# Transformer layer: two gated FFNs around sparse and differential attention

A Trainium2 kernel in Tile, and a series of changes to it. Each change is traced through the code, then its result is given.

The kernel runs a gated feed-forward block, a mixing block and a second feed-forward block over 512 rows, kept as four `x_res` tiles of 128 rows. `Stream` brings weight chunks by DMA into four `raw` slots and splits each into a high and a low F32R half in six `ring` slots, and `mm3` sums three products so that the low halves count. The mixing block interleaves gated attention (compressed keys and two full causal branches, in `nsa_compressed` and `nsa_full`) with projections, and then differential attention in `diff` with the output projection, by way of `weave` and `merge`. In the mixing block PSUM is divided into tags `"p"`, `"s"`, `"t"` and `"v"` with 2, 3, 2 and 1 banks, and large SBUF tiles share 11 slots of tag `"A"`. Tile places all semaphores from the reads and writes of each tile, and a slot passes on when the last reader of its tile is done.

## The inputs

The reference program's inputs, by name, type and shape:

~~~text
x: float32 [1, 512, 1024]
ff1_norm_pre: float32 [1, 1024]
ff1_w_gate: float32 [1, 1024, 2816]
ff1_w_up: float32 [1, 1024, 2816]
ff1_w_down: float32 [1, 2816, 1024]
ff1_norm_post: float32 [1, 1024]
mix_norm_pre: float32 [1, 1024]
w_in: float32 [1, 1024, 2840]
lambda_q1: float32 [1, 64]
lambda_k1: float32 [1, 64]
lambda_q2: float32 [1, 64]
lambda_k2: float32 [1, 64]
diff_subln: float32 [1, 128]
cmp_pe_k: float32 [1, 32, 64]
cmp_k_w1: float32 [1, 2048, 256]
cmp_k_w2: float32 [1, 256, 64]
cmp_pe_v: float32 [1, 32, 64]
cmp_v_w1: float32 [1, 2048, 256]
cmp_v_w2: float32 [1, 256, 64]
w_out: float32 [1, 1024, 1024]
mix_norm_post: float32 [1, 1024]
ff2_norm_pre: float32 [1, 1024]
ff2_w_gate: float32 [1, 1024, 2816]
ff2_w_up: float32 [1, 1024, 2816]
ff2_w_down: float32 [1, 2816, 1024]
ff2_norm_post: float32 [1, 1024]
~~~

## The kernel

This version passes the check below.

~~~python
import math
from contextlib import ExitStack
import concourse.bass as bass
import concourse.tile as tile
from concourse import mybir
from concourse.masks import make_identity
from concourse._compat import with_exitstack
F32 = mybir.dt.float32
F32R = mybir.dt.float32r
BF16 = mybir.dt.bfloat16
AF = mybir.ActivationFunctionType
ALU = mybir.AluOpType
AX = mybir.AxisListType
P = 128
D = 1024
S = 512
KT = D // P
NT = S // P
DFF = 2816
NF = DFF // P
WIN = 2840
DH = 64
NH = 8
NG = 2
HG = 4
DIFF_H = 4
NCB = 31
CHID = 256
EPS = 1e-6
NEG = -1e30
LAMBDA_INIT = 0.8 - 0.6 * math.exp(0.0)
TAIL = 4
HEAD = 2
RING = 6
class Stream:
    def __init__(self, nc, raw, ring, ahead):
        self.nc, self.raw, self.ring, self.ahead = nc, raw, ring, ahead
        self.specs, self.made, self.taken = [], [], 0
    def add(self, src, a, b, pool=None, tag="ring", bufs=RING):
        self.specs.append((src, a, b, pool, tag, bufs))
    def _make(self):
        nc = self.nc
        i = len(self.made)
        src, a, b, pool, tag, bufs = self.specs[i]
        n = a * b
        raw = self.raw.tile([P, 1024], F32, name=f"raw{i}", tag="raw", bufs=4)
        rv = raw[:, :n].rearrange("p (a b) -> p a b", a=a)
        nc.sync.dma_start(rv, src)
        t = (pool or self.ring).tile([P, 2, 1024], F32R, name=f"wp{i}", tag=tag, bufs=bufs)
        nc.scalar.copy(t[:, 0, :n], raw[:, :n])
        nc.vector.tensor_sub(t[:, 1, :n], raw[:, :n], t.bitcast(F32)[:, 0, :n])
        self.made.append(tuple(t[:, j, :n].rearrange("p (a b) -> p a b", a=a) for j in range(2)))
    def prefetch(self, n):
        while len(self.made) < min(len(self.specs), n):
            self._make()
    def next(self):
        self.prefetch(self.taken + self.ahead)
        w = self.made[self.taken]
        self.made[self.taken] = None
        self.taken += 1
        return w
@with_exitstack
def layer(ctx: ExitStack, tc: tile.TileContext, io, out):
    nc = tc.nc
    cst = ctx.enter_context(tc.tile_pool(name="cst", bufs=1))
    sb = ctx.enter_context(tc.tile_pool(name="sb", bufs=1))
    ident = cst.tile([P, P], F32, name="ident")
    make_identity(nc, ident)
    identb = cst.tile([P, P], BF16, name="identb")
    nc.vector.tensor_copy(identb, ident)
    mhalf = cst.tile([P, 4], F32, name="mhalf")
    nc.vector.memset(mhalf, -0.5)
    def slot8(name, dtype=F32R):
        return sb.tile([P, 4, 512], dtype, name=name, tag="A", bufs=11)
    def slot4(name, shape, dtype=F32):
        return sb.tile(shape, dtype, name=name, tag="M", bufs=5)
    def slot2(name, shape, dtype=F32):
        return sb.tile(shape, dtype, name=name, tag="S", bufs=14)
    def small(name, shape, dtype=F32):
        return sb.tile(shape, dtype, name=name, tag="sm", bufs=24)
    x_res = []
    def gain(name, factor):
        g = slot4(name + "_g", [P, D])
        nc.sync.dma_start(g, bass.AP(tensor=io[name].tensor, offset=io[name].offset, ap=[[0, P], [1, D]]))
        nc.vector.tensor_scalar(g, g, factor, None, op0=ALU.mult)
        return g
    ws = Stream(nc, sb, sb, RING - 1)
    def add_ffn(f):
        for c in range(NF):
            for w in ("gate", "up"):
                ws.add(io[f"{f}_w_{w}"][0, :, c * P:(c + 1) * P].rearrange("(k p) f -> p k f", p=P), KT, P)
        for c in range(NF):
            ws.add(io[f"{f}_w_down"][0, c * P:(c + 1) * P, :].rearrange("p (a b) -> p a b", a=2), 2, 512)
    def add_in(c0, n):
        for j in range(4):
            ws.add(io["w_in"][0, 256 * j:256 * (j + 1), c0:c0 + n].rearrange("(k p) f -> p k f", p=P), 2, n)
    add_ffn("ff1")
    add_in(2048, 512)
    add_in(2560, 280)
    for w in "kv":
        for j in range(4):
            ws.add(io[f"cmp_{w}_w1"][0, 512 * j:512 * (j + 1), :].rearrange("(k p) f -> p k f", p=P), 4, CHID)
    for c0 in (1536, 512, 1024, 0):
        add_in(c0, 512)
    for k in (4, 5, 6, 7, 0, 1, 2, 3):
        ws.add(io["w_out"][0, k * P:(k + 1) * P, :].rearrange("p (a b) -> p a b", a=2), 2, 512)
    add_ffn("ff2")
    def rstd(ss, n, second=None):
        w = ss.shape[-1]
        ms = small("ms", [P, w])
        nc.vector.tensor_scalar(ms, ss, second if second is not None else 0.0, n * EPS, op0=ALU.add, op1=ALU.add)
        r = small("r", [P, w])
        nc.gpsimd.tensor_tensor(r, ms, mhalf[:, :w], op=ALU.pow)
        return r
    def split(hi, lo, src):
        nc.scalar.copy(hi, src)
        nc.vector.tensor_sub(lo, src, hi.bitcast(F32))
    def new_xT(name):
        return [[slot8(f"{name}{p}{j}") for j in range(2)] for p in "hl"]
    def prenorm(t, g, xT, bank):
        x = x_res[t]
        junk = slot2("junk", [P, D], BF16)
        ss = small("ss", [P, 1])
        nc.scalar.activation(junk, x, AF.Square, accum_out=ss)
        r = rstd(ss, D)
        xn = slot4("xn", [P, D])
        nc.vector.scalar_tensor_tensor(xn, x, r, g, op0=ALU.mult, op1=ALU.mult)
        def transposes():
            for j in range(2):
                ps = bank(f"xt{j}")
                for k in range(4):
                    nc.tensor.transpose(ps[:, k * P:(k + 1) * P], xn[:, (4 * j + k) * P:(4 * j + k + 1) * P], ident)
                sl = slice(t * P, (t + 1) * P)
                split(xT[0][j][:, :, sl], xT[1][j][:, :, sl], ps.rearrange("p (k q) -> p k q", k=4))
        return transposes
    def postnorm(t, y, g):
        x = x_res[t]
        ss = small("ss2", [P, 2])
        for j in range(2):
            junk = slot2("junk", [P, 512], BF16)
            nc.scalar.activation(junk, y[j], AF.Square, accum_out=ss[:, j:j + 1])
        r = rstd(ss[:, 0:1], D, ss[:, 1:2])
        for j in range(2):
            sl = slice(j * 512, (j + 1) * 512)
            tmp = slot2("tmp", [P, 512])
            nc.vector.scalar_tensor_tensor(tmp, y[j], r, g[:, sl], op0=ALU.mult, op1=ALU.mult)
            nc.vector.tensor_add(x[:, sl], x[:, sl], tmp)
    def mm3(ps, a, b, start, stop):
        nc.tensor.matmul(ps, a[0], b[0], start=start, stop=False)
        nc.tensor.matmul(ps, a[0], b[1], start=False, stop=False)
        nc.tensor.matmul(ps, a[1], b[0], start=False, stop=stop)
    def ffn(f, xT, bank, between, after):
        h = [slot8(f"{f}h{j}", F32) for j in range((NF + 3) // 4)]
        def hv(c):
            return h[c // 4][:, c % 4, :]
        def chunk(c, wg, wu, t0, t1):
            n = t1 - t0
            ps = []
            for w in (wg, wu):
                p = bank("gu")[:, :n]
                for k in range(KT):
                    mm3(p, (w[0][:, k, :], w[1][:, k, :]),
                        tuple(xT[s][k // 4][:, k % 4, t0:t1] for s in range(2)), k == 0, k == KT - 1)
                ps.append(p)
            sg = slot2("sg", [P, 512])
            nc.scalar.activation(sg[:, :n], ps[0], AF.Silu)
            nc.vector.tensor_mul(hv(c)[:, t0:t1], sg[:, :n], ps[1])
        w = [(ws.next(), ws.next()) for _ in range(HEAD)]
        for j in range(2):
            between(j)
            for c in range(HEAD):
                chunk(c, *w[c], j * S // 2, (j + 1) * S // 2)
        for c in range(HEAD, NF):
            chunk(c, ws.next(), ws.next(), 0, S)
        y = [[bank("y") for _ in range(2)] for _ in range(NT)]
        def split_h(c):
            hh, hl = slot2("hh", [P, S], F32R), slot2("hl", [P, S], F32R)
            split(hh, hl, hv(c))
            return hh, hl
        def down(c, t, a, w):
            sl = slice(t * P, (t + 1) * P)
            for s, r in ((0, 0), (0, 1), (1, 0)):
                for j in range(2):
                    nc.tensor.matmul(y[t][j], a[s][:, sl], w[r][:, j, :], start=c == 0 and s + r == 0,
                                     stop=c == NF - 1 and s == 1)
        for c in range(NF - TAIL):
            a, w = split_h(c), ws.next()
            for t in range(NT):
                down(c, t, a, w)
        aw = [(split_h(c), ws.next()) for c in range(NF - TAIL, NF)]
        for t in range(NT):
            for c in range(TAIL):
                down(NF - TAIL + c, t, *aw[c])
            after(t, y[t])
    for t in range(NT):
        x = sb.tile([P, D], F32, name=f"x{t}", tag="x", bufs=4)
        nc.sync.dma_start(x, io["x"][0, t * P:(t + 1) * P, :])
        x_res.append(x)
        if t == 0:
            g1 = gain("ff1_norm_pre", math.sqrt(D))
            ws.prefetch(2)
    trig = cst.tile([P, NT, 4, 8], F32, name="trig")
    cmask = cst.tile([P, NT, 33], F32, name="cmask")
    dmask = cst.tile([P, P], F32, name="dmask")
    with tc.tile_pool(name="ps1", bufs=1, space=bass.MemoryType.PSUM, reuse_waits="tile") as ps1:
        def bank1(name):
            return ps1.tile([P, 512], F32, name=name, tag="b", bufs=8)
        xT = new_xT("xa")
        todo = [prenorm(t, g1, xT, bank1) for t in range(NT)]
        def between(j):
            for f in todo[2 * j:2 * j + 2]:
                f()
        xTm = []
        turn = []
        def after1(t, y):
            if t == 0:
                xTm.append(new_xT("xb"))
                after1.g = (gain("ff1_norm_post", 0.5 * math.sqrt(D)), gain("mix_norm_pre", math.sqrt(D)))
            postnorm(t, y, after1.g[0])
            turn.append(prenorm(t, after1.g[1], xTm[0], lambda n: bt(n)))
            if t in (2, 3):
                turn.pop(0)()
        psm = []
        def bp(name):
            return bank1(name) if not psm else psm[0].tile([P, 512], F32, name=name, tag="p", bufs=2)
        def bs(name):
            return psm[0].tile([P, 512], F32, name=name, tag="s", bufs=3)
        def bt(name):
            return bank1(name) if not psm else psm[0].tile([P, 512], F32, name=name, tag="t", bufs=2)
        def by(name):
            return bs(name)
        def bv(name):
            return psm[0].tile([P, 512], F32, name=name, tag="v", bufs=1)
        ffn("ff1", xT, bank1, between, after1)
        xT = xTm[0]
    nc.sync.dma_start(trig, io["trig"].rearrange("(t p) a b -> p t a b", p=P))
    nc.sync.dma_start(cmask, io["cmask"].rearrange("(t p) c -> p t c", p=P))
    nc.sync.dma_start(dmask, io["dmask"])
    mp = ExitStack()
    psm.append(mp.enter_context(tc.tile_pool(name="psm", bufs=1, space=bass.MemoryType.PSUM, reuse_waits="tile")))
    dmb = cst.tile([P, P], BF16, name="dmb")
    nc.vector.tensor_copy(dmb, dmask)
    cmb = cst.tile([P, NT, HG, 32], BF16, name="cmb")
    nc.vector.tensor_copy(cmb, cmask[:, :, None, :32].to_broadcast([P, NT, HG, 32]))
    lamt = slot2("lamt", [P, 4, DH])
    for j, n in enumerate(("lambda_q1", "lambda_k1", "lambda_q2", "lambda_k2")):
        nc.sync.dma_start(lamt[:, j, :], bass.AP(tensor=io[n].tensor, offset=io[n].offset, ap=[[0, P], [1, DH]]))
    lp = slot2("lp", [P, 2, DH])
    nc.vector.tensor_mul(lp, lamt[:, 0::2, :], lamt[:, 1::2, :])
    ls = cst.tile([P, 2], F32, name="ls")
    nc.vector.tensor_reduce(ls, lp, axis=AX.X, op=ALU.add)
    le = cst.tile([P, 2], F32, name="le")
    nc.scalar.activation(le, ls, AF.Exp)
    nlam = cst.tile([P, 1], F32, name="nlam")
    nc.vector.tensor_sub(nlam, le[:, 1:2], le[:, 0:1])
    nc.vector.tensor_scalar(nlam, nlam, 1.0, -LAMBDA_INIT, op0=ALU.mult, op1=ALU.add)
    gsub = cst.tile([P, 2 * DH], F32, name="gsub")
    nc.sync.dma_start(gsub, bass.AP(tensor=io["diff_subln"].tensor, offset=io["diff_subln"].offset,
                                    ap=[[0, P], [1, 2 * DH]]))
    nc.vector.tensor_scalar(gsub, gsub, math.sqrt(2 * DH) * (1.0 - LAMBDA_INIT), None, op0=ALU.mult)
    def project_k(ps, t, w, n, j):
        for k in (2 * j, 2 * j + 1):
            sl = slice(t * P, (t + 1) * P)
            mm3(ps[:, :n], tuple(xT[s][k // 4][:, k % 4, sl] for s in range(2)),
                tuple(w[j][s][:, k % 2, :] for s in range(2)), k == 0, k == KT - 1)
    def project(t, w, n):
        ps = bp("pr")
        for j in range(4):
            project_k(ps, t, w, n, j)
        return ps
    def rope(dst, src, t, n, o):
        r = dst.shape[2]
        xr = src.rearrange("p (n d) -> p n d", d=DH)[:, :, :16].rearrange("p n (a b) -> p n a b", a=2)
        cs = slot2("cs", [P, 2, n, 2, 8])
        for j in range(2):
            nc.vector.tensor_mul(cs[:, j], xr, trig[:, t, o + j, None, None, :].to_broadcast([P, n, 2, 8]))
        def half(j, a):
            return cs[:, j, :, a, None, :].to_broadcast([P, n, r, 8])
        nc.vector.tensor_sub(dst[:, :, :, 0:8], half(0, 0), half(1, 1))
        nc.vector.tensor_add(dst[:, :, :, 8:16], half(0, 1), half(1, 0))
    def transposed(dup, j0, n):
        ps = bt("tp")
        for j in range(n):
            nc.tensor.transpose(ps[:, j * P:(j + 1) * P], dup[:, j0 + j].rearrange("p a b -> p (a b)"), ident)
        return ps[:, :n * P].rearrange("p (n q) -> p n q", n=n)
    def stacked(dst, ps):
        nc.scalar.copy(dst, ps)
        nc.vector.tensor_sub(dst[DH:], ps[DH:], dst.bitcast(F32)[DH:])
    kT = [slot4(f"kT{b}", [P, NG, S], F32R) for b in range(2)]
    vN = [[slot2(f"v{b}{p}", [P, NT, P], F32R) for p in "hl"] for b in range(2)]
    kc2 = slot4("kc2", [P, 4, 256])
    gates = cst.tile([P, NT, NH, 3], F32, name="gates")
    def keys(b, t, src):
        dup = slot2("kdup", [P, NG, 2, DH])
        nc.scalar.copy(dup, src.rearrange("p (n d) -> p n d", d=DH)[:, :, None, :].to_broadcast([P, NG, 2, DH]))
        rope(dup, src, t, NG, 0)
        return lambda: stacked(kT[b][:, :, t * P:(t + 1) * P], transposed(dup, 0, NG))
    def group_a(t, w):
        ps = project(t, w, 512)
        cd = slot2("cdup", [P, 4, 2, DH])
        nc.scalar.copy(cd, ps[:, :256].rearrange("p (n d) -> p n d", d=DH)[:, :, None, :].to_broadcast([P, 4, 2, DH]))
        kt = keys(0, t, ps[:, 256:384])
        split(vN[0][0][:, t, :], vN[0][1][:, t, :], ps[:, 384:512])
        def rest():
            pc = transposed(cd, 0, 4)
            us = slice(t * DH, (t + 1) * DH)
            nc.scalar.copy(kc2[:DH, :, us], pc[:DH, :, 0::2])
            nc.vector.tensor_copy(kc2[DH:, :, us], pc[DH:, :, 1::2])
            kt()
        return rest
    def group_b(t, w):
        ps = project(t, w, 280)
        kt = keys(1, t, ps[:, 0:128])
        split(vN[1][0][:, t, :], vN[1][1][:, t, :], ps[:, 128:256])
        gt = gates[:, t].rearrange("p h b -> p (h b)")
        nc.scalar.activation(gt, ps[:, 256:280], AF.Exp, scale=-1.0)
        nc.vector.tensor_scalar(gt, gt, 1.0, 1.0, op0=ALU.mult, op1=ALU.add)
        nc.vector.reciprocal(gt, gt)
        nc.vector.tensor_scalar(gates[:, t, :, 0], gates[:, t, :, 0], cmask[:, t, 32:33], None, op0=ALU.mult)
        return kt
    M = NG * NCB
    kcT = cst.tile([P, NG, 32], F32R, name="kcT")
    nc.vector.memset(kcT.bitcast(F32), 0.0)
    vc = [cst.tile([32, NG, DH], F32R, name=f"vc{p}") for p in "hl"]
    def windows(i, n):
        pe = cst.tile([P, 16], F32, name=f"pe{n}")
        a = io[f"cmp_pe_{n}"]
        nc.sync.dma_start(pe, bass.AP(tensor=a.tensor, offset=a.offset, ap=[[1, P], [P, 16]]))
        X = slot8(f"X{n}", F32R).rearrange("p a b -> p (a b)").rearrange("p (s r) -> p s r", s=2)
        xr = slot4(f"xr{n}", [P, 16, NG, NCB])
        for g in range(NG):
            base = kc2[:, 2 * i + g, :]
            win = bass.AP(tensor=base.tensor, offset=base.offset, ap=[base.ap[0], [1, 16], [8, NCB]])
            nc.vector.tensor_add(xr[:, :, g, :], win, pe[:, :, None].to_broadcast([P, 16, NCB]))
        split(X[:, 0, :16 * M], X[:, 1, :16 * M], xr.rearrange("p j g c -> p (j g c)"))
        return X
    def hidden(X):
        ps = bp("cm")
        for j in range(4):
            w = ws.next()
            for q in range(4):
                k = 4 * j + q
                mm3(ps[:M, :CHID], tuple(X[:, s, k * M:(k + 1) * M] for s in range(2)),
                    tuple(w[s][:, q, :] for s in range(2)), k == 0, k == 15)
        pre = slot2("pre", [M, CHID])
        nc.scalar.copy(pre, ps[:M, :CHID])
        u = slot2("gu", [M, CHID])
        nc.vector.tensor_mul(u, pre, pre)
        nc.vector.tensor_scalar(u, u, 0.044715, 1.0, op0=ALU.mult, op1=ALU.add)
        nc.vector.tensor_mul(u, u, pre)
        nc.scalar.activation(u, u, AF.Tanh, scale=math.sqrt(2.0 / math.pi))
        nc.vector.scalar_tensor_tensor(u, u, 1.0, pre, op0=ALU.add, op1=ALU.mult)
        return u
    def compressed(n, u):
        w2r = slot2("w2r", [P, 2, DH])
        nc.sync.dma_start(w2r, io[f"cmp_{n}_w2"][0].rearrange("(k p) d -> p k d", p=P))
        dup = 2 if n == "k" else 1
        w2 = [slot2("w2", [P, 2, dup, DH], F32R) for p in "hl"]
        split(w2[0], w2[1], w2r[:, :, None, :].to_broadcast([P, 2, dup, DH]))
        pt = bt("ht")
        for k in range(2):
            nc.tensor.transpose(pt[:, k * DH:k * DH + M], u[:, k * P:(k + 1) * P], ident[:M, :M])
        hT = [slot2(f"hT{p}", [P, 2, M], F32R) for p in "hl"]
        pv = pt[:, :2 * DH].rearrange("p (k m) -> p k m", k=2)[:, :, :M]
        nc.scalar.activation(hT[0], pv, AF.Copy, scale=0.5)
        nc.vector.scalar_tensor_tensor(hT[1], pv, 0.5, hT[0].bitcast(F32), op0=ALU.mult, op1=ALU.subtract)
        def rest():
            ps = bt("c2")
            if n == "k":
                for k in range(2):
                    mm3(ps[:, :M], tuple(w2[s][:, k].rearrange("p a d -> p (a d)") for s in range(2)),
                        tuple(hT[s][:, k, :] for s in range(2)), k == 0, k == 1)
                stacked(kcT[:, :, :NCB], ps[:, :M].rearrange("p (g c) -> p g c", g=NG))
            else:
                for g in range(NG):
                    for k in range(2):
                        mm3(ps[:NCB, g * DH:(g + 1) * DH],
                            tuple(hT[s][:, k, g * NCB:(g + 1) * NCB] for s in range(2)),
                            tuple(w2[s][:, k, 0, :] for s in range(2)), k == 0, k == 1)
                split(vc[0][:NCB], vc[1][:NCB], ps[:NCB, :P].rearrange("p (g d) -> p g d", g=NG))
        return rest
    qT, qd, dk, dv = {}, {}, [], []
    def doubled(src, t, scaled):
        dup = slot4("qdup", [P, NH, 2, DH])
        nc.scalar.activation(dup, src.rearrange("p (n d) -> p n d", d=DH)[:, :, None, :].to_broadcast([P, NH, 2, DH]),
                             AF.Copy, scale=0.125 if scaled else 1.0)
        rope(dup, src, t, NH, 2 if scaled else 0)
        return dup
    def queries_T(key):
        q = slot8("qT").rearrange("p a b -> p (a b)").rearrange("p (s h q) -> p s h q", s=2, h=NH)
        for j in range(2):
            split(q[:, 0, 4 * j:4 * j + 4, :], q[:, 1, 4 * j:4 * j + 4, :], transposed(qd[key], 4 * j, 4))
        qT[key] = q
    def scores(q, h, k, i):
        L = (i + 1) * P
        ps = bs("sc")
        nc.tensor.matmul(ps[:, :L], q[:, 0, h, :], k[:, :L], start=True, stop=False)
        nc.tensor.matmul(ps[:, :L], q[:, 1, h, :], k[:, :L], start=False, stop=False)
        nc.tensor.matmul(ps[:, L - P:L], identb, dmb, start=False, stop=True)
        return ps[:, :L]
    def exps(ps, i, total):
        L = (i + 1) * P
        nm = small("nm", [P, 1])
        nc.vector.tensor_reduce(nm, ps, axis=AX.X, op=ALU.max, negate=True)
        p = slot2("p", [P, S])
        nc.scalar.activation(p[:, :L], ps, AF.Exp, bias=nm, accum_out=total)
        return p
    oN = slot8("oN", F32)
    accs = {}
    def nsa_compressed(i, g):
        st = {}
        def s():
            q, gt = qT["n", i], gates[:, i, g * HG:(g + 1) * HG, :]
            sc = bs("sc")[:, :HG * 32].rearrange("p (h c) -> p h c", h=HG)
            for h in range(HG):
                for e in range(2):
                    nc.tensor.matmul(sc[:, h, :], q[:, e, g * HG + h, :], kcT[:, g, :], start=h + e == 0, stop=False)
            nc.tensor.matmul(sc, identb, cmb[:, i], start=False, stop=True)
            mx = small("mx", [P, HG])
            nc.vector.tensor_reduce(mx, sc, axis=AX.X, op=ALU.max)
            pc = st["p"] = slot2("pc", [P, HG, 32])
            nc.vector.tensor_sub(pc, sc, mx[:, :, None].to_broadcast([P, HG, 32]))
            nc.scalar.activation(pc, pc, AF.Exp)
            l = small("l", [P, HG])
            nc.vector.tensor_reduce(l, pc, axis=AX.X, op=ALU.add)
            cf = small("cf", [P, HG])
            nc.vector.reciprocal(cf, l)
            nc.vector.tensor_mul(cf, cf, gt[:, :, 0])
            nc.vector.tensor_mul(pc, pc, cf[:, :, None].to_broadcast([P, HG, 32]))
        def t():
            pt = bt("ct")[:32]
            for h in range(HG):
                nc.tensor.transpose(pt[:, h * P:(h + 1) * P], st["p"][:, h, :], ident)
            st["t"] = slot2("ch", [32, S], F32R), slot2("cl", [32, S], F32R)
            split(*st["t"], pt)
        def v():
            acc = accs[i, g] = bv("acc")
            mm3(acc[:DH], tuple(vc[e][:NCB, g, :] for e in range(2)), tuple(x[:NCB] for x in st["t"]), True, False)
        return [(0.9, s)], [(0.5, t), (0.65, v)]
    def nsa_full(i, g, b):
        st = {"p": []}
        L = (i + 1) * P
        def s(h):
            if h == 0:
                st["l"] = small("l", [P, HG])
            sc = scores(qT["n", i], g * HG + h, kT[b][:, g, :], i)
            st["p"].append(exps(sc, i, st["l"][:, h:h + 1]))
            if h == HG - 1:
                cf = small("cf", [P, HG])
                nc.vector.reciprocal(cf, st["l"])
                nc.vector.tensor_mul(cf, cf, gates[:, i, g * HG:(g + 1) * HG, 1 + b])
                for p, j in zip(st["p"], range(HG)):
                    nc.vector.tensor_scalar(p[:, :L], p[:, :L], cf[:, j:j + 1], None, op0=ALU.mult)
        def t(kb):
            pt = bt("pt")
            for h in range(HG):
                nc.tensor.transpose(pt[:, h * P:(h + 1) * P], st["p"][h][:, kb * P:(kb + 1) * P], ident)
            st["t", kb] = slot2("th", [P, S], F32R), slot2("tl", [P, S], F32R)
            split(*st["t", kb], pt)
        def v(kb):
            acc = accs[i, g]
            mm3(acc[:DH], tuple(vN[b][e][:, kb, g * DH:(g + 1) * DH] for e in range(2)), st["t", kb],
                False, b == 1 and kb == i)
            if b == 1 and kb == i:
                qs = slice(i * P, (i + 1) * P)
                av = acc[:DH].rearrange("p (a e q) -> p a e q", a=2, e=2)
                nc.scalar.copy(oN[:DH, 2 * g:2 * g + 2, qs], av[:, :, 0, :])
                nc.vector.tensor_copy(oN[DH:, 2 * g:2 * g + 2, qs], av[:, :, 1, :])
        first = [(0.06 + 0.107 * (i + 1), lambda h=h: s(h)) for h in range(HG)]
        second = [(0.45, lambda: t(0))]
        for kb in range(1, i + 1):
            second += [(0.45, lambda kb=kb: t(kb)), (0.65, lambda kb=kb: v(kb - 1))]
        return first, second + [(0.65, lambda: v(i))]
    oT = []
    od = {}
    def diff(i, h):
        st = {"p": []}
        L = (i + 1) * P
        def s(m):
            if m == 0:
                st["l"] = small("l", [P, 2])
                if h == 0:
                    od[i] = slot2("o", [P, DIFF_H, P])
            j = 2 * h + m
            sc = scores(qT["d", i], j, dk[j // 4][:, j % 4, :], i)
            st["p"].append(exps(sc, i, st["l"][:, m:m + 1]))
            if m == 1:
                p = st["p"]
                r = small("cf", [P, 2])
                nc.vector.reciprocal(r, st["l"])
                nc.vector.tensor_mul(r[:, 1:2], r[:, 1:2], nlam)
                nc.vector.tensor_scalar(p[0][:, :L], p[0][:, :L], r[:, 0:1], None, op0=ALU.mult)
                nc.vector.scalar_tensor_tensor(p[0][:, :L], p[1][:, :L], r[:, 1:2], p[0][:, :L],
                                               op0=ALU.mult, op1=ALU.add)
        def t():
            pt = bt("pt")
            for kb in range(i + 1):
                nc.tensor.transpose(pt[:, kb * P:(kb + 1) * P], st["p"][0][:, kb * P:(kb + 1) * P], ident)
            st["t"] = slot2("th", [P, S], F32R), slot2("tl", [P, S], F32R)
            split(st["t"][0][:, :L], st["t"][1][:, :L], pt[:, :L])
        def v():
            if h % 2 == 0:
                accs["d", i] = bv("acc").rearrange("p (h d) -> p h d", h=4)
            acc = accs["d", i][:, h % 2, :]
            th, tl = st["t"]
            vs = slice(h * P, (h + 1) * P)
            for kb in range(i + 1):
                ks = slice(kb * P, (kb + 1) * P)
                nc.tensor.matmul(acc, th[:, ks], dv[0][:, kb, vs], start=h % 2 == 0 and kb == 0, stop=False)
                nc.tensor.matmul(acc, th[:, ks], dv[1][:, kb, vs], start=False, stop=False)
                nc.tensor.matmul(acc, tl[:, ks], dv[0][:, kb, vs], start=False, stop=h % 2 == 1 and kb == i)
            if h % 2 == 1:
                nc.scalar.copy(od[i][:, h - 1:h + 1, :], accs["d", i][:, :2, :])
        first = [(0.06 + 0.107 * (i + 1), lambda m=m: s(m)) for m in range(2)]
        return first, [(0.11 * (i + 1), t), (0.32 * (i + 1), v)]
    def diff_norm(i):
        o = od[i]
        sq = slot2("sq", [P, DIFF_H, P])
        nc.scalar.activation(sq, o, AF.Square)
        ss = small("ss4", [P, DIFF_H])
        nc.vector.tensor_reduce(ss, sq, axis=AX.X, op=ALU.add)
        r = rstd(ss, 2 * DH)
        for h in range(DIFF_H):
            nc.vector.scalar_tensor_tensor(o[:, h, :], o[:, h, :], r[:, h:h + 1], gsub, op0=ALU.mult, op1=ALU.mult)
    def diff_T(i):
        if len(oT[0]) == 1:
            for s in range(2):
                oT[s].append(slot8(f"oD{s}"))
        pt = bt("ot")
        for h in range(DIFF_H):
            nc.tensor.transpose(pt[:, h * P:(h + 1) * P], od[i][:, h, :], ident)
        sl = slice(i * P, (i + 1) * P)
        split(oT[0][1][:, :, sl], oT[1][1][:, :, sl], pt.rearrange("p (h q) -> p h q", h=4))
    yn = []
    def out_proj(t, k0, w, done):
        sl = slice(t * P, (t + 1) * P)
        y = []
        def step(k):
            if not y:
                y.extend(bp("y") for _ in range(2))
            if not w[k]:
                w[k].append(ws.next())
            for s, r in ((0, 0), (0, 1), (1, 0)):
                for j in range(2):
                    nc.tensor.matmul(y[j], oT[s][k0][:, k, sl], w[k][0][r][:, j, :],
                                     start=k + s + r == 0, stop=k == 3 and s == 1)
            if k == 3:
                done(t, y)
        return [(1.3, lambda k=k: step(k)) for k in range(4)]
    def part(t, j):
        return yn[t // 2][:, 2 * (t % 2) + j, :]
    def keep(t, y):
        if t == 0:
            yn.extend(slot8(f"yn{j}", F32) for j in range(2))
        for j in range(2):
            nc.scalar.copy(part(t, j), y[j])
    xTf = []
    def after_mix(t, y):
        if t == 0:
            after_mix.g = (gain("mix_norm_post", math.sqrt(D)), gain("ff2_norm_pre", math.sqrt(D)))
            xTf.append(new_xT("xc"))
        for j in range(2):
            nc.vector.tensor_add(part(t, j), part(t, j), y[j])
        y = [part(t, j) for j in range(2)]
        postnorm(t, y, after_mix.g[0])
        turn.append(prenorm(t, after_mix.g[1], xTf[0], lambda n: bt(n)))
    def projection(get, t, n, then):
        st = {}
        def step(k):
            if k == 0:
                st["ps"] = bp("pr")
            project_k(st["ps"], t, get(), n, k)
            if k == 3:
                then(st["ps"])
        return [(1.3, lambda k=k: step(k)) for k in range(4)]
    def group(n, then):
        w = []
        def get():
            if not w:
                w.extend(ws.next() for _ in range(4))
            return w
        steps, late = [], None
        for t in range(NT):
            box = []
            p = projection(get, t, n, lambda ps, t=t, box=box: box.append(then(t, ps)))
            if late is not None:
                p.insert(2, late)
            steps += p
            late = (0.9, lambda box=box: box[0] and box[0]())
        return steps, late
    def weave(main, fill):
        tm, tf = sum(c for c, _ in main), sum(c for c, _ in fill)
        dm = df = 0.0
        fill = list(fill)
        for c, f in main:
            f()
            dm += c
            while fill and df * tm < dm * tf:
                df += fill[0][0]
                fill.pop(0)[1]()
        for _, f in fill:
            f()
    def merge(a, b):
        r = []
        ta, tb = sum(c for c, _ in a) or 1, sum(c for c, _ in b) or 1
        ia = ib = 0
        ca = cb = 0.0
        while ia < len(a) or ib < len(b):
            if ib >= len(b) or (ia < len(a) and ca / ta <= cb / tb):
                ca += a[ia][0]
                r.append(a[ia])
                ia += 1
            else:
                cb += b[ib][0]
                r.append(b[ib])
                ib += 1
        return r
    def run(steps):
        for _, f in steps:
            f()
    w = [ws.next() for _ in range(4)]
    late = []
    for t in range(NT):
        late.append(group_a(t, w))
        if t < 2:
            turn.pop(0)()
        if t:
            late.pop(0)()
    wb = [ws.next() for _ in range(4)]
    lb = [group_b(0, wb)]
    late.pop(0)()
    X = [windows(0, "k"), windows(1, "v")]
    for t in range(1, NT):
        lb.append(group_b(t, wb))
        lb.pop(0)()
    uk = hidden(X[0])
    lb.pop(0)()
    uv = hidden(X[1])
    ck = compressed("k", uk)
    def then_q(t, ps):
        qd["n", t] = doubled(ps, t, True)
    def then_dk(t, ps):
        if t == 0:
            dk.extend(slot8(f"dk{j}") for j in range(2))
        dup = doubled(ps, t, False)
        def rest():
            for j in range(2):
                stacked(dk[j][:, :, t * P:(t + 1) * P], transposed(dup, 4 * j, 4))
        return rest
    def then_dv(t, ps):
        if t == 0:
            dv.extend(slot8(f"dv{p}") for p in "hl")
        split(dv[0][:, t, :], dv[1][:, t, :], ps)
    dqn = []
    def then_dq(t, ps):
        if t == 0:
            dqn.append(slot8("dqn", F32))
        v = dqn[0][:, t, :].rearrange("p (n r d) -> p n r d", n=NH, r=1)
        nc.scalar.mul(v[:, :, 0, :], ps.rearrange("p (n d) -> p n d", d=DH), 0.125)
        rope(v, ps, t, NH, 2)
    def diff_dup(t):
        dup = slot4("qdup", [P, NH, 2, DH])
        v = dqn[0][:, t, :].rearrange("p (n d) -> p n d", d=DH)
        nc.scalar.copy(dup, v[:, :, None, :].to_broadcast([P, NH, 2, DH]))
        qd["d", t] = dup
    gq, _ = group(512, then_q)
    per = len(gq) // NT
    nq_steps = [gq[0:4], gq[4:9], gq[9:14], gq[14:19]]
    run(nq_steps[0])
    cv = compressed("v", uv)
    ck()
    run(nq_steps[1])
    cv()
    queries_T(("n", 0))
    fill = nq_steps[2] + nq_steps[3]
    for then in (then_dk, then_dv, then_dq):
        steps, tail = group(512, then)
        fill += steps + [tail]
    main, second = [], []
    for i in range(NT):
        units = [u for g in range(NG) for u in (nsa_compressed(i, g), nsa_full(i, g, 0), nsa_full(i, g, 1))]
        for n, (a, b) in enumerate(units):
            main += merge(a, second)
            second = b
            if n == len(units) - 2 and i + 1 < NT:
                main.append((0.9, lambda i=i: queries_T(("n", i + 1))))
    main += second
    weave(main, fill)
    diff_dup(0)
    queries_T(("d", 0))
    oT.extend([slot8(f"oN{s}")] for s in range(2))
    for j in range(4):
        split(oT[0][0][:, j], oT[1][0][:, j], oN[:, j])
    wn, wd = [[] for _ in range(4)], [[] for _ in range(4)]
    stages, second = [], []
    for i in range(NT):
        main = []
        for h in range(DIFF_H):
            a, b = diff(i, h)
            main += merge(a, second)
            second = b
            if h == 0:
                if i:
                    main.append((0, lambda i=i: diff_norm(i - 1)))
                if i + 1 < NT:
                    main.append((0, lambda i=i: diff_dup(i + 1)))
            if h == 2 and i + 1 < NT:
                main.append((0.9, lambda i=i: queries_T(("d", i + 1))))
        stages.append(main)
    weave(stages[0] + stages[1], [x for t in range(NT) for x in out_proj(t, 0, wn, keep)])
    diff_T(0)
    weave(stages[2], out_proj(0, 1, wd, after_mix))
    diff_T(1)
    third = out_proj(1, 1, wd, after_mix)
    weave(stages[3], third[:2] + [(0.9, lambda: turn.pop(0)())] + third[2:])
    diff_T(2)
    run(second)
    third = out_proj(2, 1, wd, after_mix)
    run(third[:2])
    turn.pop(0)()
    run(third[2:])
    diff_norm(3)
    turn.pop(0)()
    diff_T(3)
    run(out_proj(3, 1, wd, after_mix))
    mp.close()
    with tc.tile_pool(name="ps2", bufs=1, space=bass.MemoryType.PSUM, reuse_waits="tile") as ps2:
        def bank2(name):
            return ps2.tile([P, 512], F32, name=name, tag="b", bufs=8)
        def after2(t, y):
            if t == 0:
                after2.g = gain("ff2_norm_post", 0.5 * math.sqrt(D))
            postnorm(t, y, after2.g)
            nc.sync.dma_start(out[0, t * P:(t + 1) * P, :], x_res[t])
        def between2(j):
            if j:
                turn.pop(0)()
        def bt(name):
            return bank2(name)
        ffn("ff2", xTf[0], bank2, between2, after2)
_INS = ["x", "ff1_norm_pre", "ff1_w_gate", "ff1_w_up", "ff1_w_down", "ff1_norm_post", "mix_norm_pre", "w_in",
        "lambda_q1", "lambda_k1", "lambda_q2", "lambda_k2", "diff_subln", "cmp_pe_k", "cmp_k_w1", "cmp_k_w2",
        "cmp_pe_v", "cmp_v_w1", "cmp_v_w2", "w_out", "mix_norm_post", "ff2_norm_pre", "ff2_w_gate", "ff2_w_up",
        "ff2_w_down", "ff2_norm_post"]
def _constants(np):
    f = np.float32
    inv = f(500000.0) ** (-np.arange(0, 16, 2, dtype=f) / f(16))
    ang = np.arange(S, dtype=f)[:, None] * inv[None, :]
    cos, sin = np.cos(ang), np.sin(ang)
    trig = np.stack([cos, sin, cos * f(0.125), sin * f(0.125)], axis=1).astype(f)
    t = np.arange(S)[:, None]
    c = np.arange(32)[None, :]
    valid = (16 * c + 31 <= t) & (c < NCB)
    cmask = np.concatenate([np.where(valid, f(0), f(NEG)), (t >= 31).astype(f)], axis=1).astype(f)
    i = np.arange(P)
    dmask = np.where(i[None, :] <= i[:, None], f(0), f(NEG)).astype(f)
    return {"trig": trig, "cmask": cmask, "dmask": dmask}
def kernel(**inputs):
    import numpy as np
    import concourse.bacc as bacc
    from concourse.bass_utils import run_bass_kernel_spmd
    nc = bacc.Bacc("TRN2", target_bir_lowering=False, num_devices=1, dynamic_dma_scratch_size=1024)
    arrays = {n: np.ascontiguousarray(inputs[n]) for n in _INS}
    arrays.update(_constants(np))
    io = {n: nc.dram_tensor(n, a.shape, F32, kind="ExternalInput").ap() for n, a in arrays.items()}
    out = nc.dram_tensor("out", (1, S, D), F32, kind="ExternalOutput").ap()
    with tile.TileContext(nc) as tc:
        layer(tc, io, out)
    r = run_bass_kernel_spmd(nc, [arrays], core_ids=[0])
    return r.results[0]["out"]
~~~

## The check

Each version is built for the chip and then run in the instruction-level simulator with its race detector on. The run must end, and the outputs must be finite and agree with the reference within bounds. A version can fail by a data race (a PSUM bank conflict among them), a semaphore race, a deadlock, NaN or inf, wrong values, a read of memory that it has not written, or a refusal by the build. The simulator fills memory that was never written with NaN and refuses most reads of bytes that still belong to an earlier tile. Tile gives a tile its slot at its first write; tiles of one tag take their slots in the order in which the code first writes them, while other ready work may be reordered; a deadlock over slots is found when the kernel is built.

## Change 1, to the kernel above

~~~diff
--- before.py
+++ after.py
@@ -559,9 +559,6 @@
         if t == 0:
             after_mix.g = (gain("mix_norm_post", math.sqrt(D)), gain("ff2_norm_pre", math.sqrt(D)))
             xTf.append(new_xT("xc"))
-        for j in range(2):
-            nc.vector.tensor_add(part(t, j), part(t, j), y[j])
-        y = [part(t, j) for j in range(2)]
         postnorm(t, y, after_mix.g[0])
         turn.append(prenorm(t, after_mix.g[1], xTf[0], lambda n: bt(n)))
     def projection(get, t, n, then):
~~~

The change removes from `after_mix` the loop that adds `y[j]` into `part(t, j)` and the rebinding of `y`, so `postnorm` receives the PSUM tiles of `out_proj` directly. Two things are to be checked: whether the `y` given to `postnorm` holds the contributions of both halves of `oT`, and whether those tag `"p"` tiles stay held until the last read in `postnorm`.

The loop `for k in (4, 5, 6, 7, 0, 1, 2, 3):` streams `w_out` so that the first four chunks land in `wn` and the last four in `wd`. `out_proj(t, 0, wn, keep)` multiplies `oT[s][0]`, the split of `oN`, by rows 512 to 1023, and `keep` copies both sums into `part(t, j)`. `out_proj(t, 1, wd, after_mix)` takes new `bp("y")` tiles, opens them with `start=k + s + r == 0` and reads `oT[s][1]` against rows 0 to 511. A start matmul overwrites its outputs (the Trainium skill, "PSUM — Partial Sum Buffer"). So `y` holds the differential half alone, and the other half stays in `yn`.

Tag `"p"` has two slots, one per `y[j]`. In `postnorm` the `Square` activation and the `scalar_tensor_tensor` read both tiles, and the next `bp` tile waits for those reads. The tiles stay held.

`postnorm` therefore takes both its sum of squares and its numerator from one of two summands. Every `x_res[t]` receives a wrong update, which the second feed-forward block carries into `out`.

Verdict: it gives wrong values.

Result: the version gave wrong values.

~~~text
output 0 (1, 512, 1024): relative error 2.118e-01 (under 2e-2 is asked for); farthest at (0, 0, 691): -2.019073486328125 for 1.0700808763504028
~~~

## Change 2, to the kernel above

~~~diff
--- before.py
+++ after.py
@@ -486,12 +486,11 @@
             st["p"].append(exps(sc, i, st["l"][:, m:m + 1]))
             if m == 1:
                 p = st["p"]
-                r = small("cf", [P, 2])
+                r = st["r"] = small("cf", [P, 2])
                 nc.vector.reciprocal(r, st["l"])
-                nc.vector.tensor_mul(r[:, 1:2], r[:, 1:2], nlam)
-                nc.vector.tensor_scalar(p[0][:, :L], p[0][:, :L], r[:, 0:1], None, op0=ALU.mult)
-                nc.vector.scalar_tensor_tensor(p[0][:, :L], p[1][:, :L], r[:, 1:2], p[0][:, :L],
-                                               op0=ALU.mult, op1=ALU.add)
+                c = small("c", [P, 1])
+                nc.vector.scalar_tensor_tensor(c, r[:, 1:2], nlam, st["l"][:, 0:1], op0=ALU.mult, op1=ALU.mult)
+                nc.vector.scalar_tensor_tensor(p[0][:, :L], p[1][:, :L], c, p[0][:, :L], op0=ALU.mult, op1=ALU.add)
         def t():
             pt = bt("pt")
             for kb in range(i + 1):
@@ -499,18 +498,15 @@
             st["t"] = slot2("th", [P, S], F32R), slot2("tl", [P, S], F32R)
             split(st["t"][0][:, :L], st["t"][1][:, :L], pt[:, :L])
         def v():
-            if h % 2 == 0:
-                accs["d", i] = bv("acc").rearrange("p (h d) -> p h d", h=4)
-            acc = accs["d", i][:, h % 2, :]
+            acc = bv("acc")[:, :P]
             th, tl = st["t"]
             vs = slice(h * P, (h + 1) * P)
             for kb in range(i + 1):
                 ks = slice(kb * P, (kb + 1) * P)
-                nc.tensor.matmul(acc, th[:, ks], dv[0][:, kb, vs], start=h % 2 == 0 and kb == 0, stop=False)
+                nc.tensor.matmul(acc, th[:, ks], dv[0][:, kb, vs], start=kb == 0, stop=False)
                 nc.tensor.matmul(acc, th[:, ks], dv[1][:, kb, vs], start=False, stop=False)
-                nc.tensor.matmul(acc, tl[:, ks], dv[0][:, kb, vs], start=False, stop=h % 2 == 1 and kb == i)
-            if h % 2 == 1:
-                nc.scalar.copy(od[i][:, h - 1:h + 1, :], accs["d", i][:, :2, :])
+                nc.tensor.matmul(acc, tl[:, ks], dv[0][:, kb, vs], start=False, stop=kb == i)
+            nc.scalar.activation(od[i][:, h, :], acc, AF.Copy, scale=st["r"][:, 0:1])
         first = [(0.06 + 0.107 * (i + 1), lambda m=m: s(m)) for m in range(2)]
         return first, [(0.11 * (i + 1), t), (0.32 * (i + 1), v)]
     def diff_norm(i):
~~~

In `diff` the change combines unnormalised `p` tiles through a new scalar `c`, gives each head its own `acc`, and applies `st["r"][:, 0:1]` at evacuation. Two things are to be checked: whether scaling `p[0] + c * p[1]` by `r[:, 0:1]` equals the earlier weighted difference, and whether `st["r"]` keeps its tag `"sm"` slot until `v` reads it without blocking later `small` tiles.

`r` is the reciprocal of `st["l"]`, so `r[:, 0:1]` is 1/l0 and `r[:, 1:2]` is 1/l1. The new line makes `c` = (1/l1) · `nlam` · l0. Scaling `p[0] + c * p[1]` by 1/l0 gives `p[0]`/l0 + `nlam` · `p[1]`/l1, which is the weighted difference. The factor may come after the matmuls, because `acc` has queries on its partitions, and so has `r`. Each `acc` opens with `start=kb == 0` in the single `"v"` bank, and the `AF.Copy` activation empties it before the next head's first matmul takes it.

Tag `"sm"` has 24 slots. `v` of head h is merged with the scores of head h + 1. Between the write of `r` and that `v`, the code can first write `c`, three tiles of `diff_norm`, two of the next head (`l` and one `nm`, since `merge` puts `v` before the second score step) and six of one `after_mix`: 12 tiles at most. With `r` itself that is 13, so the later `small` tiles find slots, and `v` waits on none of them.

Verdict: it passes the check.

Result: the version passed the check.

## Change 3, to the kernel above

~~~diff
--- before.py
+++ after.py
@@ -36,19 +36,19 @@
     def __init__(self, nc, raw, ring, ahead):
         self.nc, self.raw, self.ring, self.ahead = nc, raw, ring, ahead
         self.specs, self.made, self.taken = [], [], 0
-    def add(self, src, a, b, pool=None, tag="ring", bufs=RING):
-        self.specs.append((src, a, b, pool, tag, bufs))
+    def add(self, src, a, b, eng=None):
+        self.specs.append((src, a, b, eng or self.nc.vector))
     def _make(self):
         nc = self.nc
         i = len(self.made)
-        src, a, b, pool, tag, bufs = self.specs[i]
+        src, a, b, eng = self.specs[i]
         n = a * b
         raw = self.raw.tile([P, 1024], F32, name=f"raw{i}", tag="raw", bufs=4)
         rv = raw[:, :n].rearrange("p (a b) -> p a b", a=a)
         nc.sync.dma_start(rv, src)
-        t = (pool or self.ring).tile([P, 2, 1024], F32R, name=f"wp{i}", tag=tag, bufs=bufs)
+        t = self.ring.tile([P, 2, 1024], F32R, name=f"wp{i}", tag="ring", bufs=RING)
         nc.scalar.copy(t[:, 0, :n], raw[:, :n])
-        nc.vector.tensor_sub(t[:, 1, :n], raw[:, :n], t.bitcast(F32)[:, 0, :n])
+        eng.tensor_sub(t[:, 1, :n], raw[:, :n], t.bitcast(F32)[:, 0, :n])
         self.made.append(tuple(t[:, j, :n].rearrange("p (a b) -> p a b", a=a) for j in range(2)))
     def prefetch(self, n):
         while len(self.made) < min(len(self.specs), n):
@@ -93,7 +93,8 @@
             ws.add(io[f"{f}_w_down"][0, c * P:(c + 1) * P, :].rearrange("p (a b) -> p a b", a=2), 2, 512)
     def add_in(c0, n):
         for j in range(4):
-            ws.add(io["w_in"][0, 256 * j:256 * (j + 1), c0:c0 + n].rearrange("(k p) f -> p k f", p=P), 2, n)
+            ws.add(io["w_in"][0, 256 * j:256 * (j + 1), c0:c0 + n].rearrange("(k p) f -> p k f", p=P), 2, n,
+                   nc.gpsimd)
     add_ffn("ff1")
     add_in(2048, 512)
     add_in(2560, 280)
~~~

The change replaces the pool, tag and bufs arguments of `Stream.add` with an engine, and moves the low-half `tensor_sub` of the `w_in` chunks to `nc.gpsimd`. Two things are to be checked: whether all operands of that subtraction lie where `nc.gpsimd` can reach them, and whether the `ring` and `raw` slots can still be handed on while `rstd` shares that engine.

The subtraction reads `raw[:, :n]` and `t.bitcast(F32)[:, 0, :n]` and writes `t[:, 1, :n]`. `raw` and `t` both come from the pool `sb`, so all three operands are in SBUF, on the same 128 partitions. `nc.gpsimd` reaches SBUF and computes ordinary elementwise work in fp32 (the Trainium skill, "GPSIMD Engine Reference"), so the low half keeps its value. Every printed `ws.add` passes a source and two sizes, and the tile still uses `tag="ring", bufs=RING`.

The `ff1` specs are chunks 0 to 65, and taking chunk 65 makes chunks up to 69. `aw` holds 62 to 65 and chunks 66 and 67 fill the six `ring` slots, so the `nc.scalar.copy` of 68 waits until `down` for `t` = 3 has read chunk 62. Its subtraction follows that copy. The `pow` in `rstd`, called through `after1` in this span, reads `ms` and `mhalf`, and nothing of chunk 68, so it can go ahead as ready work. Chunks 68 and 69 hold two of four `raw` slots meanwhile; every slot is handed on.

Verdict: it passes the check.

Result: the version passed the check.

## Change 4, on top of change 3

~~~diff
--- before.py
+++ after.py
@@ -100,11 +100,12 @@
     add_in(2560, 280)
     for w in "kv":
         for j in range(4):
-            ws.add(io[f"cmp_{w}_w1"][0, 512 * j:512 * (j + 1), :].rearrange("(k p) f -> p k f", p=P), 4, CHID)
+            ws.add(io[f"cmp_{w}_w1"][0, 512 * j:512 * (j + 1), :].rearrange("(k p) f -> p k f", p=P), 4, CHID,
+                   nc.gpsimd)
     for c0 in (1536, 512, 1024, 0):
         add_in(c0, 512)
     for k in (4, 5, 6, 7, 0, 1, 2, 3):
-        ws.add(io["w_out"][0, k * P:(k + 1) * P, :].rearrange("p (a b) -> p a b", a=2), 2, 512)
+        ws.add(io["w_out"][0, k * P:(k + 1) * P, :].rearrange("p (a b) -> p a b", a=2), 2, 512, nc.gpsimd)
     add_ffn("ff2")
     def rstd(ss, n, second=None):
         w = ss.shape[-1]
~~~

The change also passes `nc.gpsimd` for the `cmp_k_w1`, `cmp_v_w1` and `w_out` chunks, so their low halves are computed there. Two things are to be checked: whether the matmuls in `hidden` and `out_proj` read each `wp` tile only after its `nc.gpsimd` write, and whether these subtractions and the `pow` in `rstd` admit an order that frees every `ring` slot.

`_make` stores in `self.made` two views of one tile `t`: index 0 written by `nc.scalar.copy`, index 1 by `eng.tensor_sub`. `hidden` passes `w[s][:, q, :]` for both values of `s` to `mm3`, and `out_proj` reads `w[k][0][r][:, j, :]` for `r` 0 and 1. Tile sees these as reads of what `nc.gpsimd` wrote and makes the matmul wait on that instruction. It completes once all eight cores have landed their writes (the Trainium skill, "GPSIMD Engine Reference"), so the low half is whole when read.

The `cmp` chunks are 74 to 81. Chunks 76 and 77 wait for the last reads of 70 and 71, in `group_b(3, ...)`, whose `xT` rests on the `pow` calls of `after1`, earlier in the code. The `w_out` chunks are 98 to 105. `wn` keeps 98 to 101, chunks 102 and 103 fill the ring, and 104 and 105 wait for `out_proj(3, 0, wn, keep)`, which needs `oT[s][0]` and `"p"` tiles emptied by copies. The `pow` of `diff_norm(0)` reads `ms` and `mhalf`, so it fits on either side. Every slot comes free.

Verdict: it passes the check.

Result: the version passed the check.

## Change 5, to the kernel above

~~~diff
--- before.py
+++ after.py
@@ -103,7 +103,8 @@
     for c0 in (1536, 512, 1024, 0):
         add_in(c0, 512)
     for k in (4, 5, 6, 7, 0, 1, 2, 3):
-        ws.add(io["w_out"][0, k * P:(k + 1) * P, :].rearrange("p (a b) -> p a b", a=2), 2, 512)
+        tag = {} if k not in (2, 3) else dict(tag="A", bufs=11)
+        ws.add(io["w_out"][0, k * P:(k + 1) * P, :].rearrange("p (a b) -> p a b", a=2), 2, 512, **tag)
     add_ffn("ff2")
     def rstd(ss, n, second=None):
         w = ss.shape[-1]
~~~

The change places the `w_out` chunks for `k` 2 and 3 in tag `"A"` with 11 buffers instead of tag `"ring"`. Two things are to be checked: whether the 11 `"A"` slots let `yn`, `oD`, `qT` and `xc` be first written without waiting on work behind them, and whether the `"t"` PSUM tiles of `prenorm` and `diff` can always drain while those chunks are held.

A `wp` tile, `[P, 2, 1024]`, takes 8 KiB per partition, as a `slot8` tile does, so tag `"A"` stays 11 slots of that size. Chunks 104 and 105, two `dk`, two `dv`, `dqn`, two `oN{s}`, `yn[0]` and one `qT` fill it. Each next `qT` needs the previous one's head 3 scores; for the third, `yn[1]` takes that slot and `out_proj(3, 0, wn, keep)` then frees both `oN{s}`. The second `oD` gets the slot of `dqn` after `diff_dup(3)`. None of these readers needs the waiting tile, so they run ahead as ready work.

The tight point is `turn.pop(0)()` in `stages[3]`: two each of `dk`, `dv`, `yn`, `oD` and chunks, plus `qT`, make 11, and `xt0`, `xt1` hold both `"t"` slots. Head 1's scores free `dk[0]`. The last three scores, one of head 2 and two of head 3, fit the three `"s"` slots and free `qT` and `dk[1]`. Three `xc` tiles are written, `xt0` drains, `t` of heads 1 and 2 runs, and `after_mix` for `t` = 1 frees `yn[0]` for the fourth.

Verdict: it passes the check.

Result: the version passed the check.

## Change 6, on top of change 4

~~~diff
--- before.py
+++ after.py
@@ -105,7 +105,7 @@
     for c0 in (1536, 512, 1024, 0):
         add_in(c0, 512)
     for k in (4, 5, 6, 7, 0, 1, 2, 3):
-        ws.add(io["w_out"][0, k * P:(k + 1) * P, :].rearrange("p (a b) -> p a b", a=2), 2, 512, nc.gpsimd)
+        ws.add(io["w_out"][0, k * P:(k + 1) * P, :].rearrange("p (a b) -> p a b", a=2), 2, 512)
     add_ffn("ff2")
     def rstd(ss, n, second=None):
         w = ss.shape[-1]
~~~

The change drops the `nc.gpsimd` argument from the `w_out` chunks, so their low halves are subtracted on the default engine, while the `w_in` and `cmp` chunks keep `nc.gpsimd`. Two things are to be checked: whether `eng or self.nc.vector` gives every `w_out` spec a valid engine, and whether `raw` and `ring` slots passing between chunks of different engines are reused only after their last reader.

The `w_out` call now passes a source, 2 and 512, so `eng` is `None` and `self.specs.append((src, a, b, eng or self.nc.vector))` stores `nc.vector` for chunks 98 to 105. `_make` unpacks four fields and calls `eng.tensor_sub` on SBUF operands, which that engine reads and writes. `n` is 1024, the full width of each half, so both views that `out_proj` reads are written.

Chunks 66 to 97 carry `nc.gpsimd`. With four `raw` slots, `raw98` takes one that an earlier `w_in` chunk used. That tile has two readers, `nc.scalar.copy` and the `nc.gpsimd` subtraction, and its release depends on both, so the DMA into `raw98` follows them. In the six `ring` slots, the first writer of `wp98` is its `nc.scalar.copy`. The tile it succeeds was last read by `mm3` in `project_k`, and those matmuls read the low half, hence after its `nc.gpsimd` write. The copy follows those matmuls, and the `nc.vector` subtraction follows the copy whose output it reads. Neither slot changes hands before its last reader.

Verdict: it passes the check.

Result: the version passed the check.
